# A change to a kernel

A Trainium2 kernel in raw Bass. Each change is traced through the code before it is run; then its result is given, and at the end why.

## The inputs

From the reference program:

~~~python
D_MODEL = 1024
BATCH = 1
SEQ = 512
DEPTH = 2
EPS = 1e-6
D_FF = 2816
RET_HEADS = 4
RET_DK = 128
RET_DV = 256
RET_QK = RET_HEADS * RET_DK
RET_V = RET_HEADS * RET_DV
RET_CHUNK = 128
ROPE_BASE = 10000.0
DIL_CONFIGS = ((128, 1), (512, 4), (2048, 16))
DIL_HEADS_PER_GROUP = 4
DIL_HEADS = DIL_HEADS_PER_GROUP * len(DIL_CONFIGS)
DIL_DH = 128
DIL_WIDTH = DIL_HEADS * DIL_DH
DIL_OUT = DIL_HEADS_PER_GROUP * DIL_DH
N_BUCKETS = 32
MAX_DISTANCE = 1024
NEG = -1e30
IN_SIZES = (RET_QK, RET_QK, RET_V, RET_V, DIL_WIDTH, DIL_WIDTH, DIL_WIDTH, D_MODEL, D_MODEL)
IN_WIDTH = sum(IN_SIZES)
IN_SPLITS = tuple(int(s) for s in np.cumsum(IN_SIZES)[:-1])
kernel_name = "hybrid_retention_dilated_macaron_encoder"
_drawn_inputs = setup_inputs
def setup_inputs(seed: int = 0) -> dict:
    key = jax.random.key(seed)
    ks = jax.random.split(key, 24)
    f32 = jnp.float32
    nrm = lambda k, shape, fan_in: jax.random.normal(k, shape, f32) * (fan_in ** -0.5)
    gain = lambda k, shape: 1.0 + 0.02 * jax.random.normal(k, shape, f32)
    decay_exp = (5.0 + jnp.arange(RET_HEADS, dtype=f32))[None, None, :] + \
        0.25 * jax.random.uniform(ks[9], (DEPTH, 2, RET_HEADS), f32)
    return {
        "x": jax.random.normal(ks[0], (BATCH, SEQ, D_MODEL), f32),
        "rel_bias": 0.2 * jax.random.normal(ks[1], (N_BUCKETS, DIL_HEADS), f32),
        "norm_ffn1": gain(ks[2], (DEPTH, D_MODEL)),
        "ffn1_gate": nrm(ks[3], (DEPTH, D_MODEL, D_FF), D_MODEL),
        "ffn1_up": nrm(ks[4], (DEPTH, D_MODEL, D_FF), D_MODEL),
        "ffn1_down": nrm(ks[5], (DEPTH, D_FF, D_MODEL), D_FF),
        "norm_mix": gain(ks[6], (DEPTH, D_MODEL)),
        "w_in": nrm(ks[7], (DEPTH, D_MODEL, IN_WIDTH), D_MODEL),
        "b_gate": 0.02 * jax.random.normal(ks[8], (DEPTH, 2 * D_MODEL), f32),
        "ret_decay_exp": decay_exp,
        "ret_norm": gain(ks[10], (DEPTH, RET_V)),
        "w_ret_o": nrm(ks[11], (DEPTH, RET_V, D_MODEL), RET_V),
        "dil_q_norm": gain(ks[12], (DEPTH, DIL_DH)),
        "dil_k_norm": gain(ks[13], (DEPTH, DIL_DH)),
        "w_dil_o": nrm(ks[14], (DEPTH, DIL_OUT, D_MODEL), DIL_OUT),
        "w_out": nrm(ks[15], (DEPTH, D_MODEL, D_MODEL), D_MODEL),
        "norm_ffn2": gain(ks[16], (DEPTH, D_MODEL)),
        "ffn2_gate": nrm(ks[17], (DEPTH, D_MODEL, D_FF), D_MODEL),
        "ffn2_up": nrm(ks[18], (DEPTH, D_MODEL, D_FF), D_MODEL),
        "ffn2_down": nrm(ks[19], (DEPTH, D_FF, D_MODEL), D_FF),
    }
def setup_inputs(seed=0):
    import zlib
    import numpy as np
    out = dict(_drawn_inputs(seed))
    spreads = {}
    factors = {'rel_bias': 3.463,
     'norm_ffn1': 3.932,
     'norm_mix': 2.862,
     'b_gate': 8.0,
     'ret_norm': 6.281,
     'dil_q_norm': 8.0,
     'dil_k_norm': 8.0,
     'norm_ffn2': 5.128}
    for name, (base, spread) in spreads.items():
        noise = np.random.default_rng([zlib.crc32(name.encode()), seed]).standard_normal(out[name].shape)
        drawn = base * np.exp(spread * noise) if base else spread * noise
        out[name] = __import__('jax').numpy.asarray(drawn.astype(out[name].dtype))
    for name, factor in factors.items():
        out[name] = (out[name] * factor).astype(out[name].dtype)
    return out
~~~

## The kernel

This version passes the check below. Parts that the changes do not touch are left out, as marked.

~~~python
import math
from typing import NamedTuple
import numpy as np
import concourse.bass as bass
from concourse import mybir
from contextlib import ExitStack
P = 128
SEQ, D_MODEL, DEPTH, D_FF = 512, 1024, 2, 2816
RET_HEADS, RET_DK, RET_DV = 4, 128, 256
DIL_GROUPS, DIL_HPG, DIL_DH = 3, 4, 128
N_BUCKETS, MAX_DISTANCE, EPS, NEG = 32, 1024, 1e-6, -1e30
KT = D_MODEL // P
NB = SEQ // P
C_RQ, C_RK, C_RV, C_RG = 0, 512, 1024, 2048
C_DQ, C_DK, C_DV, C_GR, C_GD = 3072, 4608, 6144, 7680, 8704
# ... lines 16 to 25 left out
TOK = SEQ // 2
# ... lines 27 to 33 left out
R_N = (0, 8, 16)
R_BG, R_RN, R_QN, R_KN, ROWS = 24, 40, 48, 49, 50
class Unit(NamedTuple):
    index: object
    slot: int
# ... lines 39 to 61 stand in the diff
    return Unit(layer * ITEMS_LAYER + FFN_ITEMS + loop * loop_units + fixed, fixed % 2,
                layer * turns(0, MIX_UNITS) + loop * turns(fixed, fixed + loop_units) + turns(0, fixed),
                layer * TILES_LAYER + FFN_TILES + loop * loop_tiles + sum(MIX_TILES[:fixed]), MIX_TILES[fixed - 1] if fixed else 8)
# ... lines 65 to 68 left out
def build(nc, x, rel_bias, rows_t, ffn1_gate, ffn1_up, ffn1_down, w_in,
# ... lines 70 to 73 left out
    ds = bass.ds
# ... lines 75 to 80 left out
    rows = "l (k p) c -> p l k c"
    win_v, reto_v, dilo_v, wout_v = (w.rearrange(rows, p=P) for w in (w_in, w_ret_o, w_dil_o, w_out))
# ... lines 83 to 86 left out
    with ctx:
        def sb(name, shape, dt=fp32):
            return ctx.enter_context(nc.sbuf_tensor(name, shape, dt))
        def sem(name):
            return ctx.enter_context(nc.semaphore(name))
# ... lines 92 to 94 left out
        w_hi, w_lo = ((r[:, 0:2048], r[:, 4096:6144]) for r in (ring_hi, ring_lo))
        xs = sb("xs", [P, KT, SEQ])
        h_hi = sb("h_hi", [P, KT, SEQ], f32r)
        h_lo = sb("h_lo", [P, KT, SEQ], f32r)
# ... lines 99 to 101 left out
        ret_v_hi = ring_hi[:, 2048:3072].rearrange("p (b n) -> p b n", n=RET_DV)
        r_b = sb("r_b", [P, SEQ])
# ... lines 104 to 121 left out
        ones = sb("ones", [P, 2])
# ... lines 123 to 126 left out
        work = sb("work", [P, 16, SEQ])
# ... lines 128 to 130 left out
        n_var, n_seed, n_a, n_b, r_col = (tiny(f"n_{k}") for k in ("var", "seed", "a", "b", "r"))
        t_var, t_seed, t_a, t_b, t_r = (tiny(f"t_{k}") for k in ("var", "seed", "a", "b", "r"))
# ... lines 133 to 138 left out
        PB = [ctx.enter_context(nc.psum_tensor(f"proj{i}", [P, SEQ], fp32)) for i in range(4)]
        AB = [ctx.enter_context(nc.psum_tensor(f"acc{i}", [P, SEQ], fp32)) for i in range(4)]
# ... lines 141 to 171 left out
        ret_v = work[:, 0:2, :].rearrange("p t (b n) -> p (t b) n", n=RET_DV)
        silu = work[:, 2:4, :]
        dil_v = work[:, 4:7, :].rearrange("p g (b n) -> p g b n", n=P)
# ... lines 175 to 182 left out
        ret_sq = [work[:, 9, :], work[:, 14, :]]
# ... lines 184 to 190 left out
        bias_in, decay_in, dist_in, params_in, rope_in = (
            sem(k) for k in ("bias_in", "decay_in", "dist_in", "params_in", "rope_in"))
        relb_one = sem("relb_one")
        first_hi = sem("first_hi")
        bias_mm, bias_evicted = sem("bias_mm"), sem("bias_evicted")
        bias_first = sem("bias_first")
# ... lines 197 to 203 stand in the diff
        gq_ready, h_hi_ready, h_lo_ready = sem("gq_ready"), sem("h_hi_ready"), sem("h_lo_ready")
        x_squared, ssq_added, norm_sum, norm_var = (sem(k) for k in ("x_squared", "ssq_added", "norm_sum", "norm_var"))
        norm_newton, norm_bcast = sem("norm_newton"), sem("norm_bcast")
        r_ready, rope_tables, r6_ready = sem("r_ready"), sem("rope_tables"), sem("r6_ready")
        gate_scaled, sig_ready, gated_ready, up_scaled = (sem(k) for k in ("gate_scaled", "sig_ready", "gated_ready", "up_scaled"))
# ... lines 209 to 217 left out
        swapped, rope_step, ret_v_ready, rg_scaled = (sem(k) for k in ("swapped", "rope_step", "ret_v_ready", "rg_scaled"))
        rg_sig, silu_ready, ret_s, ret_p, ret_pv = (sem(k) for k in ("rg_sig", "silu_ready", "ret_s", "ret_p", "ret_pv"))
        ret_o_read, ret_sum, ret_var, ret_newton, ret_bcast = (
            sem(k) for k in ("ret_o_read", "ret_sum", "ret_var", "ret_newton", "ret_bcast"))
        ret_sq_added, ret_qk_hi, ret_qk_lo, ret_pt_hi, ret_pt_lo, ret_v_hi_ready, ret_v_lo_ready = (
            sem(k) for k in ("ret_sq_added", "ret_qk_hi", "ret_qk_lo", "ret_pt_hi", "ret_pt_lo", "ret_v_hi_ready",
                             "ret_v_lo_ready"))
        ret_y, ret_hi, ret_lo = sem("ret_y"), sem("ret_hi"), sem("ret_lo")
        qk_var, qk_newton = sem("qk_var"), sem("qk_newton")
        qkv_read, qkv_copied, qk_squared, qk_reduced, qk_summed, k_scaled, qk_turned, qk_ready = (
            sem(k) for k in ("qkv_read", "qkv_copied", "qk_squared", "qk_reduced", "qk_summed", "k_scaled", "qk_turned", "qk_ready"))
        dil_s, dil_biased, dil_max, dil_exp, dil_p = (
            sem(k) for k in ("dil_s", "dil_biased", "dil_max", "dil_exp", "dil_p"))
        perm_in, st_spread, st_moved, st_step, st_exp, v_out, v_in = (
            sem(k) for k in ("perm_in", "st_spread", "st_moved", "st_step", "st_exp", "v_out", "v_in"))
# ... lines 233 to 239 left out
        def _(sp):
# ... lines 241 to 244 left out
            def slot(u, n=2048):
                return raw[:, u.slot:u.slot + 1, 0:n]
            def cols256(u, w, layer, col):
                v = slot(u).rearrange("p o (k c) -> p o k c", c=2 * P)
                load(u, [(v[:, :, k:k + 4, :], w[:, ds(layer, 1), k:k + 4, ds(col, 2 * P)]) for k in (0, 4)])
            def two_cols128(u, w, layer, col0, col1):
                v = slot(u).rearrange("p o (k c) -> p o k c", c=2 * P)
                load(u, [(v[:, :, :, 0:P], w[:, ds(layer, 1), :, ds(col0, P)]),
                         (v[:, :, :, P:2 * P], w[:, ds(layer, 1), :, ds(col1, P)])])
            def cols128(u, w, layer, col, kt):
# ... lines 255 to 268 stand in the diff
                sp.dma_start(place, w[:, ds(l, 1), 4 * half:4 * half + 4, q * GRP:(q + 1) * GRP]).then_inc(ffn_landed[which][half], 16)
# ... lines 270 to 273 left out
            def ffn(l, f):
# ... lines 275 to 305 left out
                for p in range(PAIRS):
# ... lines 307 to 312 left out
                    for g in (0, 1):
                        if q + g + 1 == GROUPS:
                            break
                        for piece, which, half in ((1, 0, 0), (2, 1, 0), (5, 0, 1), (6, 1, 1)):
# ... lines 317 to 331 stand in the diff
                    for b in range(NB):
# ... lines 333 to 447 left out
        def _(pe):
            def three(o, s_hi, s_lo, m_hi, m_lo, start, stop):
                pe.matmul(o, s_hi, m_hi, start=start, stop=False)
                pe.matmul(o, s_hi, m_lo, start=False, stop=False)
                return pe.matmul(o, s_lo, m_hi, start=False, stop=stop)
            def begin(u):
                pe.wait_ge(weights_lo, u.index + 1 + LO_CREDIT)
            def tile_cols(u, bank, t, fresh=None, width=2 * P, between={}):
                tile_of(w_hi[u.slot], w_lo[u.slot], bank, t, fresh, width, between)
            def tile_of(hi, lo, bank, t, fresh=None, width=2 * P, between={}):
                for k in range(KT):
                    for step in between.get(k, ()):
                        step()
                    if fresh is not None:
                        pe.wait_ge(h_lo_ready, 8 * fresh + k + 1 + FREE)
# ... lines 463 to 479 stand in the diff
                if N == 0:
                    pe.wait_ge(ones_set, 1)
                for b in range(NB):
                    last = pe.matmul(AB[0][:, b:b + 1], ssq[:, b * P:(b + 1) * P], ones[:, 0:1], start=True, stop=True)
                last.then_inc(norm_sum, 1)
            def spread(bank, col):
                for b in range(NB):
                    last = pe.matmul(bank[:, b * P:(b + 1) * P], col(b).to_broadcast([P, P]), ident[:, :],
                                     start=True, stop=True)
                return last
# ... lines 490 to 617 left out
            def dil_move(H, l):
                pe.wait_ge(perm_in, 16 * (l + 1))
                pe.wait_ge(st_spread, H + 1)
                pe.wait_ge(ret_o_read, 4 * H + 4)
                pe.matmul(AB[2][:, 32:64], to_block, sp_x[:, 0:32], start=True, stop=True)
                pe.matmul(AB[2][:, 0:32], to_tile, sp_x[:, 32:64], start=True, stop=True).then_inc(st_moved, 1)
            def dil_turn(H, i):
                pe.wait_ge(dil_p, 8 * H + 2 * i + 2)
                if i >= 2:
                    pe.wait_ge(dil_t_act, 4 * H + i - 1 + FREE)
                for c in range(4) if i else (1, 2, 3):
                    last = pe.transpose(AB[i % 2][:, c * P:(c + 1) * P], s_t[i][:, c * P:(c + 1) * P], ident[:, :])
# ... lines 630 to 636 stand in the diff
                pe.matmul(o, dil_v[:, 1, i, :], p[:, 2 * P:3 * P], start=i == 0, stop=False)
                pe.matmul(o, dil_v[:, 2, i, :], p[:, 3 * P:4 * P], start=False, stop=False)
            def dil_near(H):
# ... lines 640 to 643 left out
                for i in range(1, NB):
                    for c in (0, 1):
                        last = pe.matmul(o[:, 2 * i - 1:2 * i + 1], dil_v[:, 0, i - 1 + c, :], s_t[i][:, c * P:(c + 1) * P],
# ... lines 647 to 656 left out
            def ret_values(H, n, a):
                if a == 0:
                    pe.wait_ge(ret_v_lo_ready, 2 * H + 2)
                    pe.wait_ge(dil_lo, H + FREE)
                pe.wait_ge(ret_pt_lo, 4 * H + a + 1)
                for e in (0, 1):
                    c = (a % 2) * RET_DV + e * P
                    last = three(AB[2 + e][:, :], ret_v_hi[:, a, e * P:(e + 1) * P], v_lo[a // 2][:, c:c + P],
                                 pt_split(y_hi_flat, n, a), pt_split(y_lo_flat, n, a), a == 0, a == NB - 1)
                last.then_inc(ret_pv, 1)
            def qk_turn(H, i):
                x, bank = TURNS[i]
                if x % 2 or x == 0:
                    pe.wait_ge(k_scaled, 3 * H + x // 2 + 1)
                else:
                    pe.wait_ge(qkv_copied, 12 * H + 4 * (x // 2) + 4)
                if i == 0:
# ... lines 674 to 689 stand in the diff
                turn = lambda b: lambda: dil_turn(H - 1, b)
                values = lambda b: lambda: dil_values(H - 1, b)
                scores = lambda b: lambda: dil_scores(H - 1, b)
                near_values = lambda: dil_near(H - 1)
                kq = lambda i: lambda: qk_turn(H - 1, i)
                tile_cols(u, PB[0], 0, first, between={7: [kq(4), kq(5)]} if prev else {})
                bank_read(H - 1, 2, 1)
                tile_cols(u, PB[1], 1, between={4: [scores(0), scores(1)]} if prev else {5: [lambda: norm_sums(first)]})
# ... lines 698 to 778 stand in the diff
                    tile_cols(u, PB[t], t if at is None else at, width=width, between=between)
                def branch(u, M, t, k0, k1, col, between={}):
                    pe.wait_ge(mg_y, 2 * M + 2)
                    product(u, PB[2 + t], k0, k1, col, between)
                def product(u, bank, k0, k1, col, between={}):
                    for k in range(k0, k1):
# ... lines 785 to 787 left out
                        last = three(bank[:, :], w_hi[u.slot][:, c:c + P], w_lo[u.slot][:, c:c + P],
# ... lines 789 to 878 left out
        def _(act):
            def split(u, n=2048):
                act.wait_ge(raw_landed[u.slot], 32 * (u.turn + 1))
                act.wait_ge(tiles_done, u.tile - u.before + FIRST_CREDIT)
# ... lines 883 to 889 stand in the diff
                act.wait_ge(tiles_done, tile + 1 + FIRST_CREDIT)
            def gained_hi(N, m):
                act.activation(h_hi[:, m, :], xs[:, m, :], ACT.Copy,
                               scale=pars[N // 3][:, R_N[N % 3] + m:R_N[N % 3] + m + 1]).then_inc(h_hi_ready, 1)
# ... lines 894 to 1040 left out
            def dil_out(H, j):
                act.wait_ge(dil_pv, H + 1)
                act.activation(y_hi[:, ds(8 + j, 1), :], AB[3][:, :].unsqueeze(1), ACT.Copy).then_inc(dil_hi, 1)
            def swap_halves(H, i, tile):
# ... lines 1045 to 1049 left out
                act.activation(swap[0:64, :], PB[i][64:128, :], ACT.Copy).then_inc(swapped, 1)
                act.activation(swap[64:128, :], PB[i][0:64, :], ACT.Copy).then_inc(swapped, 1)
# ... lines 1052 to 1059 stand in the diff
                return (place[:, ds(2 * parts * n + parts * e, parts), :],
                        source.rearrange("p (h c) -> p h c", h=parts))
            def scores_hi(H, n, a):
                act.wait_ge(ret_p, 4 * H + a + 1 + FREE)
                if a >= 2:
                    act.wait_ge(ret_pv, 4 * H + a - 1)
                place, source = y_tile(n, a % 2, 1 + a // 2, ret_pt[a % 2])
# ... lines 1067 to 1078 stand in the diff
                for i in (0, 1):
                    c = (2 * g + i) * NB + b
                    act.activation(sq_out[:, i, 0:P], xs[:, 2 * g + i, b * P:(b + 1) * P], ACT.Square,
                                   accum_out=qk_ss[:, c:c + 1]).then_inc(qk_summed, 1)
            def qk_turned_copy(H, i):
                x, bank = TURNS[i]
# ... lines 1085 to 1091 left out
                    place, source = by_rank(place), source.rearrange("p (b g x) -> p b g x", b=NB, g=NG)
                act.activation(place, source, ACT.Copy,
# ... lines 1094 to 1102 stand in the diff
                    qk_turned_copy(H - 1, 4)
                swap_halves(H, 0, T)
                if prev:
                    qk_turned_copy(H - 1, 5)
                    rope_hi(H, n, 0)
# ... lines 1108 to 1174 stand in the diff
                    place, source = y_tile(n, e, 4, ret_og[e])
                    act.activation(place, source, ACT.Copy).then_inc(ret_hi, 1)
# ... lines 1177 to 1268 left out
        def _(dve):
            def split(u, n=2048):
                dve.wait_ge(weights_hi, u.index + 1)
                dve.tensor_tensor(w_lo[u.slot][:, 0:n], raw[:, u.slot, 0:n], w_hi[u.slot][:, 0:n].bitcast(fp32),
                                  ALU.subtract).then_inc(weights_lo, 1)
            def done(tile):
                dve.wait_ge(tiles_done, tile + 1 + FIRST_CREDIT)
# ... lines 1276 to 1279 left out
            def rsqrt(y, y0, a, b, var, counter, at):
                def step(i, ins):
                    ins.then_inc(counter, 1)
                    if i < 7:
                        dve.wait_ge(counter, at + i + 1)
                step(0, dve.tensor_scalar(y0.bitcast(mybir.dt.int32), var.bitcast(mybir.dt.int32), -0.5, float(0x5F3759DF), ALU.mult, ALU.add))
                step(1, dve.tensor_tensor(a, y0, y0, ALU.mult))
                step(2, dve.tensor_tensor(b, a, var, ALU.mult))
                step(3, dve.scalar_tensor_tensor(a, b, -10.0 / 3, b, ALU.add, ALU.mult))
                step(4, dve.scalar_tensor_tensor(b, a, 5.0, y0, ALU.add, ALU.mult))
                step(5, dve.scalar_tensor_tensor(a, b, -0.5 * 27 / 512, b, ALU.mult, ALU.mult))
                step(6, dve.tensor_tensor(y0, a, var, ALU.mult))
                step(7, dve.scalar_tensor_tensor(y, y0, 9.0 / 16, b, ALU.add, ALU.mult))
# ... lines 1293 to 1531 left out
            def dil_spread(H, l):
                dve.wait_ge(perm_in, 16 * (l + 1))
                dve.wait_ge(dil_exp, 8 * H + 8)
# ... lines 1535 to 1544 stand in the diff
                                          row_of.unsqueeze(2).to_broadcast([P, 2, 8, NB]), ALU.mult))
                step(2, dve.tensor_reduce(other.rearrange("p d k s -> p (d k s)"), sp_x.rearrange("p (n k) -> p n k", k=NB),
                                          axis=AX.X, op=ALU.add))
# ... lines 1548 to 1553 stand in the diff
                step(8, dve.tensor_tensor(den, w_x[:, 0], w_x[:, 1], ALU.add))
                step(9, dve.reciprocal(rden, den))
                step(10, dve.tensor_tensor(coef, e_x[:, 0], rden, ALU.mult))
# ... lines 1557 to 1559 left out
            def dil_out(H, j):
                dve.wait_ge(dil_hi, H + 1)
                dve.tensor_tensor(y_lo[:, ds(8 + j, 1), :], AB[3][:, :].unsqueeze(1),
                                  y_hi[:, ds(8 + j, 1), :].bitcast(fp32), ALU.subtract).then_inc(dil_lo, 1)
            def rope(H, i, between=()):
# ... lines 1565 to 1571 stand in the diff
            def rope_lo(H, n, i):
                hi, lo = (k_hi, k_lo) if i else (q_split(y_hi_flat, n), q_split(y_lo_flat, n))
                dve.wait_ge(ret_qk_hi, 2 * H + i + 1)
                dve.tensor_tensor(lo, xs[:, 6 + i, :], hi.bitcast(fp32), ALU.subtract).then_inc(ret_qk_lo, 1)
# ... lines 1576 to 1579 left out
            def qk_reduce(H, g):
                dve.wait_ge(qk_squared, 2 * H + g + 1)
                dve.tensor_reduce(qk_ss[:, 2 * g * NB:(2 * g + 2) * NB], sq_out.rearrange("p i (b n) -> p (i b) n", b=NB),
                                  axis=AX.X, op=ALU.add).then_inc(qk_reduced, 1)
# ... lines 1584 to 1593 left out
            def qk_factors(H, part):
                c = slice(0, 4 * NB) if part == 0 else slice(4 * NB, NQ)
                dve.wait_ge(qk_var, 4 * H + 2 * part + 2)
                rsqrt(q_y[:, c], q_seed[:, c], q_a[:, c], q_b[:, c], q_var[:, c], qk_newton, 18 * H + 9 * part)
                dve.wait_ge(qk_newton, 18 * H + 9 * part + 8)
# ... lines 1599 to 1605 stand in the diff
                for g in ((1,), (2,))[part]:
                    dve.wait_ge(qkv_copied, 12 * H + 4 * g + 4)
# ... lines 1608 to 1610 left out
            def scores_lo(H, n, a):
                dve.wait_ge(ret_pt_hi, 4 * H + a + 1)
                dve.tensor_tensor(pt_split(y_lo_flat, n, a), ret_pt[a % 2], pt_split(y_hi_flat, n, a).bitcast(fp32),
# ... lines 1614 to 1624 stand in the diff
                    dve.tensor_copy(r6[:, :].rearrange("p (t b) -> p t b", b=NB),
                                    r_col[:, :].unsqueeze(1).to_broadcast([P, 6, NB])).then_inc(r6_ready, 1)
# ... lines 1627 to 1635 left out
                if prev:
                    dil_softmax(H - 1, 0)
# ... lines 1638 to 1644 stand in the diff
                rope_lo(H, n, 0)
# ... lines 1646 to 1689 stand in the diff
                for e in (0, 1):
                    dve.tensor_tensor(ret_og[e], ret_og[e], AB[3][:, :], ALU.mult).then_inc(ret_y, 1)
# ... lines 1692 to 1700 left out
            def merge(l):
# ... lines 1702 to 1720 left out
                T = unit(l, MERGE_BASE).tile
# ... lines 1722 to 1727 left out
                dil_softmax(H, 2)
# ... lines 1729 to 1734 stand in the diff
                gate(T + 3, 0, 1)
# ... lines 1736 to 1894 left out
~~~

## The check

Each version is built for the chip and then run in the instruction-level simulator with its race detector on. The run must end, and the outputs must be finite and agree with the reference within bounds. A version can fail by a data race, a semaphore race, a deadlock, NaN or inf, wrong values, a read of memory that it has not written, or a refusal by the build. The simulator fills memory that was never written with NaN and refuses most reads of bytes that still belong to an earlier tile.

## Change 1, to the kernel above

~~~diff
--- before.py
+++ after.py
@@ -39,23 +39,26 @@
     turn: object
     tile: object
     before: int
-HEAD_TILES = [2, 4, 2, 4, 8, 4, 8, 4]
+HEAD_TILES = [2, 4, 4, 2, 4, 4, 4, 4]
 MERGE_TILES = [2, 1, 1, 1, 1, 2] + [2, 8, 2, 2, 2] * (KT // 2 - 1) + [8]
 MERGE_UNITS = len(MERGE_TILES)
 MIX_TILES = HEAD_TILES * RET_HEADS + MERGE_TILES
 MIX_UNITS = len(MIX_TILES)
 HEAD_BASE, MERGE_BASE = 0, len(HEAD_TILES) * RET_HEADS
-QKV_UNITS = [8 * n + 3 + i for n in range(RET_HEADS) for i in range(5)]
+QKV_UNITS = [8 * n + i for n in range(RET_HEADS) for i in (1, 2, 4, 5, 6, 7)]
 ITEMS_LAYER, TILES_LAYER = 2 * FFN_ITEMS + MIX_UNITS, 2 * FFN_TILES + sum(MIX_TILES)
 FIRST_CREDIT = 9
 FREE = 1
 LO_CREDIT = 2
-QKV = 3 * P
-QKV_PARTS = (((0, 0, 5),), ((0, 5, 8), (1, 0, 2)), ((1, 2, 6),), ((1, 6, 8), (2, 0, 3)), ((2, 3, 8),))
-QKV_WORDS = [sum(k1 - k0 for _, k0, k1 in parts) * QKV for parts in QKV_PARTS]
-QKV_DONE = (12, 24, 32)
+TOKEN_COLS = (((C_RV, 2, RET_DV), (C_DQ, 1, P)),
+              ((C_DK, 1, P), (C_DQ + 4 * P, 1, P), (C_DK + 4 * P, 1, P), (C_DV, 1, P)),
+              ((C_DQ + 8 * P, 1, P), (C_DK + 8 * P, 1, P), (C_DV + 4 * P, 1, P), (C_DV + 8 * P, 1, P)))
+WIDTHS = (3 * P, 4 * P, 4 * P)
+QKV_PARTS = ((0, 0, 5), (0, 5, 8), (1, 0, 4), (1, 4, 8), (2, 0, 4), (2, 4, 8))
+QKV_WORDS = [(k1 - k0) * WIDTHS[t] for t, k0, k1 in QKV_PARTS]
+QKV_DONE = (6, 16, 24)
 QKV_CREDIT = 4
-TURNS = ((2, 1), (0, 0), (1, 1), (3, 0), (4, 1), (5, 0))
+TURNS = ((2, 1), (0, 0), (1, 1), (3, 2), (4, 1), (5, 0))
 def unit(layer, fixed, loop=0, loop_units=0, loop_tiles=0):
     def turns(first, last):
         return sum(1 for i in range(first, last) if i % 2 == fixed % 2 and i not in QKV_UNITS)
@@ -197,7 +200,7 @@
         dstep, d_exp, d_log, decay_done = sem("dstep"), sem("d_exp"), sem("d_log"), sem("decay_done")
         bias_out, decay_out, bias_exp, decay_exp = (sem(k) for k in ("bias_out", "decay_out", "bias_exp", "decay_exp"))
         raw_landed = [sem("raw_landed0"), sem("raw_landed1")]
-        qkv_landed = [sem(f"qkv_landed{i}") for i in range(5)]
+        qkv_landed = [sem(f"qkv_landed{i}") for i in range(6)]
         ffn_landed = [[sem(f"ffn_landed{which}{half}") for half in (0, 1)] for which in (0, 1)]
         down_landed = sem("down_landed")
         weights_hi, weights_lo, tiles_done = sem("weights_hi"), sem("weights_lo"), sem("tiles_done")
@@ -255,14 +258,14 @@
                 v = slot(u, kt * P).rearrange("p o (k c) -> p o k c", c=P)
                 load(u, [(v[:, :, k:k + kt // 2, :], w[:, ds(layer, 1), k:k + kt // 2, ds(col, P)]) for k in (0, kt // 2)])
             def qkv_cols(u, layer, n, i):
-                v = slot(u, 15 * P).rearrange("p o (k s c) -> p o k s c", s=3, c=P)
+                t, k0, k1 = QKV_PARTS[i]
+                v = slot(u, QKV_WORDS[i]).rearrange("p o (k c) -> p o k c", c=WIDTHS[t])
                 sp.wait_ge(weights_lo, u.index + 1)
                 at = 0
-                for g, k0, k1 in QKV_PARTS[i]:
-                    for s, col in enumerate((C_DQ, C_DK, C_DV)):
-                        sp.dma_start(v[:, :, at:at + k1 - k0, s, :],
-                                     win_v[:, ds(layer, 1), k0:k1, ds(col + 4 * g * P + n * P, P)]).then_inc(qkv_landed[i], 16)
-                    at += k1 - k0
+                for col, blocks, step in TOKEN_COLS[t]:
+                    sp.dma_start(v[:, :, :, at:at + blocks * P],
+                                 win_v[:, ds(layer, 1), k0:k1, ds(col + n * step, blocks * P)]).then_inc(qkv_landed[i], 16)
+                    at += blocks * P
             def gate_up(l, f, which, half, q):
                 place = raw[:, which:which + 1, half * PIECE:(half + 1) * PIECE].rearrange("p o (k c) -> p o k c", c=GRP)
                 w = (gate_v, up_v)[which][f]
@@ -317,15 +320,16 @@
                             after(I + PROD * g + piece)
                             gate_up(l, f, which, half, q + g + 1)
             def head_units(l, n):
-                at = lambda k: unit(l, HEAD_BASE + k, n, 8, 36)
+                at = lambda k: unit(l, HEAD_BASE + k, n, 8, 28)
                 two_cols128(at(0), win_v, l, C_RQ + n * P, C_RK + n * P)
-                cols256(at(1), win_v, l, C_RV + n * RET_DV)
+                qkv_cols(at(1), l, n, 0)
                 sp.wait_ge(ret_p, 4 * (4 * l + n) + FREE)
                 sp.dma_start(raw[:, 2:3, BIASES:BIASES + DECAYS].rearrange("p o (c i) -> p o c i", i=P), decay_full[:, ds(4 * l + n, 1), :, :]).then_inc(decay_landed, 16)
-                cols256(at(2), win_v, l, C_RG + n * RET_DV)
-                for i in range(5):
-                    qkv_cols(at(3 + i), l, n, i)
-                sp.wait_ge(qkv_read, 12 * (4 * l + n) + 4 + QKV_CREDIT)
+                qkv_cols(at(2), l, n, 1)
+                cols256(at(3), win_v, l, C_RG + n * RET_DV)
+                for i in range(2, 6):
+                    qkv_cols(at(2 + i), l, n, i)
+                sp.wait_ge(qkv_read, 8 * (4 * l + n) + 4 + QKV_CREDIT)
                 sp.dma_start(v_rows, dil_v[:, 0, :, :]).then_inc(v_out, 16)
                 sp.wait_ge(v_out, 16 * (4 * l + n) + 16)
                 for half in (0, 1):
@@ -463,17 +467,13 @@
                     c = k * width + t * P
                     last = three(bank[:, :], hi[:, c:c + P], lo[:, c:c + P], h_hi[:, k, :], h_lo[:, k, :], k == 0, k == KT - 1)
                 last.then_inc(tiles_done, 1)
-            def tile_qkv(u, b, k0, k1, at):
+            def tile_tokens(u, bank, b, i):
+                t, k0, k1 = QKV_PARTS[i]
+                w, rows = WIDTHS[t], slice(b * P, (b + 1) * P)
                 for k in range(k0, k1):
-                    c, t = (at + k - k0) * QKV, slice(b * P, (b + 1) * P)
-                    last = three(PB[b][:, 0:QKV], h_hi[:, k, t], h_lo[:, k, t],
-                                 w_hi[u.slot][:, c:c + QKV], w_lo[u.slot][:, c:c + QKV], k == 0, k == KT - 1)
-                last.then_inc(tiles_done, 1)
-            def tile_tokens(u, bank, b):
-                for k in range(KT):
-                    c, t = k * 2 * P, slice(b * P, (b + 1) * P)
-                    last = three(bank[:, 0:2 * P], h_hi[:, k, t], h_lo[:, k, t],
-                                 w_hi[u.slot][:, c:c + 2 * P], w_lo[u.slot][:, c:c + 2 * P], k == 0, k == KT - 1)
+                    c = (k - k0) * w
+                    last = three(bank[:, 0:w], h_hi[:, k, rows], h_lo[:, k, rows],
+                                 w_hi[u.slot][:, c:c + w], w_lo[u.slot][:, c:c + w], k == 0, k == KT - 1)
                 last.then_inc(tiles_done, 1)
             def norm_sums(N):
                 pe.wait_ge(ssq_added, 3 * (N + 1))
@@ -630,7 +630,7 @@
                 last.then_inc(dil_t, 1)
             def dil_values(H, i):
                 if i == 0:
-                    pe.wait_ge(qkv_read, 12 * H + 12 + QKV_CREDIT)
+                    pe.wait_ge(qkv_read, 8 * H + 8 + QKV_CREDIT)
                     pe.wait_ge(ret_y, 4 * H + 2)
                 pe.wait_ge(dil_t_act, 4 * H + i + 1 + FREE)
                 o, p = AB[3][:, i * P:(i + 1) * P], s_t[i]
@@ -674,16 +674,18 @@
                     pe.wait_ge(dil_t_act, 4 * H + FREE)
                 elif i == 1:
                     pe.wait_ge(ret_var, H + 1)
+                elif i == 3:
+                    pe.wait_ge(ret_o_read, 4 * H + 4)
                 else:
-                    pe.wait_ge(qk_ready, 6 * H + i - 1)
+                    pe.wait_ge(qk_ready, 6 * H + (0, 0, 1, 0, 3, 2)[i])
                 for b in range(NB):
                     last = pe.transpose(AB[bank][:, b * P:(b + 1) * P], xs[:, x, b * P:(b + 1) * P], ident[:, :])
                 last.then_inc(qk_turned, 1)
             def bank_read(H, g, b):
-                pe.wait_ge(qkv_read, 12 * H + 4 * g + b + 1 + QKV_CREDIT)
+                pe.wait_ge(qkv_read, 8 * H + 4 * (g - 1) + b + 1 + QKV_CREDIT)
             def heads(l, n, prev, first=None):
                 H = 4 * l + n
-                at = lambda k: unit(l, HEAD_BASE + k, n, 8, 36)
+                at = lambda k: unit(l, HEAD_BASE + k, n, 8, 28)
                 u = at(0)
                 begin(u)
                 bank_read(H - 1, 2, 0)
@@ -698,81 +700,79 @@
                 u = at(1)
                 begin(u)
                 bank_read(H - 1, 2, 2)
-                tile_tokens(u, PB[2], 0)
+                tile_tokens(u, PB[2], 0, 0)
                 if first is not None:
                     norm_spread(first)
                 if prev:
                     dil_scores(H - 1, 2)
                     dil_scores(H - 1, 3)
                 bank_read(H - 1, 2, 3)
-                tile_tokens(u, PB[3], 1)
+                tile_tokens(u, PB[3], 1, 0)
                 pe.wait_ge(rope_step, 6 * H + 1)
-                tile_tokens(u, PB[0], 2)
+                tile_tokens(u, PB[0], 2, 0)
                 pe.wait_ge(rope_step, 6 * H + 4)
-                tile_tokens(u, PB[1], 3)
+                tile_tokens(u, PB[1], 3, 0)
+                if prev:
+                    dil_move(H - 1, l)
                 u = at(2)
                 begin(u)
-                pe.wait_ge(ret_v_ready, 4 * H + 1)
-                tile_cols(u, PB[2], 0, between={1: [lambda: dil_move(H - 1, l)], 6: [turn(0), turn(1)]} if prev else {})
-                pe.wait_ge(ret_v_ready, 4 * H + 2)
-                tile_cols(u, PB[3], 1, between={2: [turn(2), turn(3), values(0), values(1)], 6: [values(2), values(3), near_values]} if prev else {})
+                for b in range(NB):
+                    tile_tokens(u, PB[(b + 2) % 4], b, 1)
                 u = at(3)
                 begin(u)
-                pe.wait_ge(ret_v_ready, 4 * H + 3)
-                tile_qkv(u, 0, 0, 5, 0)
-                pe.wait_ge(ret_v_ready, 4 * H + 4)
-                tile_qkv(u, 1, 0, 5, 0)
-                pe.wait_ge(rg_scaled, 2 * H + 1)
-                tile_qkv(u, 2, 0, 5, 0)
-                pe.wait_ge(rg_scaled, 2 * H + 2)
-                tile_qkv(u, 3, 0, 5, 0)
+                pe.wait_ge(ret_v_ready, 4 * H + 1)
+                tile_cols(u, PB[2], 0, between={3: [turn(0), turn(1)]} if prev else {})
+                pe.wait_ge(ret_v_ready, 4 * H + 2)
+                tile_cols(u, PB[3], 1, between={1: [turn(2), turn(3), values(0), values(1)], 5: [values(2), values(3), near_values]} if prev else {})
                 u = at(4)
                 begin(u)
-                tile_qkv(u, 0, 5, 8, 0)
+                pe.wait_ge(ret_v_ready, 4 * H + 3)
+                tile_tokens(u, PB[0], 0, 2)
                 ret_scores(H, n, 0)
-                for b in range(1, NB):
-                    tile_qkv(u, b, 5, 8, 0)
+                pe.wait_ge(ret_v_ready, 4 * H + 4)
+                tile_tokens(u, PB[1], 1, 2)
+                pe.wait_ge(rg_scaled, 2 * H + 1)
+                tile_tokens(u, PB[2], 2, 2)
                 ret_scores(H, n, 1)
                 ret_values(H, n, 0)
-                for b in range(NB):
-                    bank_read(H, 0, b)
-                    tile_qkv(u, b, 0, 2, 3)
+                pe.wait_ge(rg_scaled, 2 * H + 2)
+                tile_tokens(u, PB[3], 3, 2)
+                u = at(5)
+                begin(u)
+                tile_tokens(u, PB[0], 0, 3)
                 ret_scores(H, n, 2)
                 ret_values(H, n, 1)
-                u = at(5)
-                begin(u)
-                tile_qkv(u, 0, 2, 6, 0)
-                tile_qkv(u, 1, 2, 6, 0)
+                tile_tokens(u, PB[1], 1, 3)
+                tile_tokens(u, PB[2], 2, 3)
                 ret_scores(H, n, 3)
                 ret_values(H, n, 2)
-                tile_qkv(u, 2, 2, 6, 0)
-                tile_qkv(u, 3, 2, 6, 0)
+                tile_tokens(u, PB[3], 3, 3)
                 ret_values(H, n, 3)
                 u = at(6)
                 begin(u)
                 for b in range(NB):
-                    tile_qkv(u, b, 6, 8, 0)
-                pe.wait_ge(ret_sq_added, H + 1)
-                pe.wait_ge(ret_p, 4 * H + 4 + FREE)
-                for b in range(NB):
-                    last = pe.matmul(AB[0][:, b:b + 1], ret_sq[0][:, b * P:(b + 1) * P], ones[:, 0:1],
-                                     start=True, stop=True)
-                last.then_inc(ret_sum, 1)
-                for b in range(NB):
                     bank_read(H, 1, b)
-                    tile_qkv(u, b, 0, 3, 2)
+                    tile_tokens(u, PB[b], b, 4)
+                    if b == 1:
+                        pe.wait_ge(ret_sq_added, H + 1)
+                        pe.wait_ge(ret_p, 4 * H + 4 + FREE)
+                        for c in range(NB):
+                            last = pe.matmul(AB[0][:, c:c + 1], ret_sq[0][:, c * P:(c + 1) * P], ones[:, 0:1],
+                                             start=True, stop=True)
+                        last.then_inc(ret_sum, 1)
                 u = at(7)
                 begin(u)
-                tile_qkv(u, 0, 3, 8, 0)
+                tile_tokens(u, PB[0], 0, 5)
+                pe.wait_ge(ret_newton, 8 * H + 8)
+                pe.wait_ge(ret_o_read, 4 * H + 4)
+                spread(AB[3], lambda b: t_r[:, b:b + 1]).then_inc(ret_bcast, 1)
                 qk_turn(H, 0)
-                tile_qkv(u, 1, 3, 8, 0)
-                pe.wait_ge(ret_newton, 8 * H + 8)
-                spread(AB[3], lambda b: t_r[:, b:b + 1]).then_inc(ret_bcast, 1)
+                tile_tokens(u, PB[1], 1, 5)
+                tile_tokens(u, PB[2], 2, 5)
                 qk_turn(H, 1)
                 qk_turn(H, 2)
-                tile_qkv(u, 2, 3, 8, 0)
                 qk_turn(H, 3)
-                tile_qkv(u, 3, 3, 8, 0)
+                tile_tokens(u, PB[3], 3, 5)
             def merge(l):
                 def gate(u, M, t, at=None, width=2 * P, between={}):
                     pe.wait_ge(mg_scaled, 2 * M + t + 1)
@@ -883,7 +883,7 @@
                 act.activation(w_hi[u.slot][:, 0:n], raw[:, u.slot, 0:n], ACT.Copy).then_inc(weights_hi, 1)
             def split_qkv(u, H, i):
                 n = QKV_WORDS[i]
-                act.wait_ge(qkv_landed[i], 48 * len(QKV_PARTS[i]) * (H + 1))
+                act.wait_ge(qkv_landed[i], 16 * len(TOKEN_COLS[QKV_PARTS[i][0]]) * (H + 1))
                 act.wait_ge(tiles_done, u.tile - u.before + FIRST_CREDIT)
                 act.activation(w_hi[u.slot][:, 0:n], raw[:, u.slot, 0:n], ACT.Copy).then_inc(weights_hi, 1)
             def done(tile):
@@ -1052,8 +1052,10 @@
             def rope_hi(H, n, i):
                 act.wait_ge(rope_step, 6 * H + 3 * i + 3)
                 act.activation(mg_hi[:, 1:2, :] if i else y_hi[:, ds(8 + n, 1), :], xs[:, 6 + i:7 + i, :], ACT.Copy).then_inc(ret_qk_hi, 1)
-            def ret_values(H, b, tile, bank):
-                done(tile)
+            def ret_values(H, b, tile):
+                bank = PB[(b + 2) % 4]
+                done(tile + QKV_DONE[0] + b)
+                act.activation(xs[:, 0, b * P:(b + 1) * P], bank[:, RET_DV:RET_DV + P], ACT.Copy).then_inc(qkv_copied, 1)
                 act.activation(ret_v[:, b, :], bank[:, 0:RET_DV], ACT.Copy, scale=r_col[:, b:b + 1]).then_inc(ret_v_ready, 1)
             def y_tile(n, e, parts, source):
                 place = y_hi[:, :, :].rearrange("p t (h c) -> p (t h) c", h=parts)
@@ -1067,12 +1069,16 @@
                 act.activation(place, source, ACT.Copy).then_inc(ret_pt_hi, 1)
             def qkv(H, g, b, tile):
                 done(tile + QKV_DONE[g] + b)
-                act.activation(xs[:, 2 * g:2 * g + 2, b * P:(b + 1) * P], PB[b][:, 0:2 * P].rearrange("p (i n) -> p i n", i=2),
-                               ACT.Copy).then_inc(qkv_copied, 1)
-                act.activation(dil_v[:, g, b, :], PB[b][:, 2 * P:3 * P], ACT.Copy,
-                               scale=r_col[:, b:b + 1]).then_inc(qkv_read, 1)
+                t = slice(b * P, (b + 1) * P)
+                if g == 1:
+                    act.activation(xs[:, 1:4, t], PB[b][:, 0:3 * P].rearrange("p (i n) -> p i n", i=3), ACT.Copy).then_inc(qkv_copied, 1)
+                    act.activation(dil_v[:, 0, b, :], PB[b][:, 3 * P:4 * P], ACT.Copy, scale=r_col[:, b:b + 1]).then_inc(qkv_read, 1)
+                else:
+                    act.activation(xs[:, 4:6, t], PB[b][:, 0:2 * P].rearrange("p (i n) -> p i n", i=2), ACT.Copy).then_inc(qkv_copied, 1)
+                    act.activation(dil_v[:, 1:3, b, :], PB[b][:, 2 * P:4 * P].rearrange("p (i n) -> p i n", i=2), ACT.Copy,
+                                   scale=r_col[:, b:b + 1]).then_inc(qkv_read, 1)
             def qk_square(H, g):
-                act.wait_ge(qkv_copied, 12 * H + 4 * g + 4)
+                act.wait_ge(qkv_copied, 12 * H + 8)
                 act.activation(sq_out, xs[:, 2 * g:2 * g + 2, :], ACT.Square).then_inc(qk_squared, 1)
             def qk_square_sum(H, g, b):
                 act.wait_ge(qkv_copied, 12 * H + 4 * g + b + 1)
@@ -1094,9 +1100,9 @@
                                scale=par[:, R_KN:R_KN + 1] if x % 2 else gq[:, 0:1]).then_inc(qk_ready, 1)
             def heads(l, n, prev, first=None):
                 H = 4 * l + n
-                at = lambda k: unit(l, HEAD_BASE + k, n, 8, 36)
+                at = lambda k: unit(l, HEAD_BASE + k, n, 8, 28)
                 T = at(0).tile
-                split(at(1))
+                split_qkv(at(1), H, 0)
                 if first is not None:
                     norm_copy(first)
                 if prev:
@@ -1108,67 +1114,63 @@
                     dil_exps(H - 1, 0)
                     dil_exps(H - 1, 1)
                 if first is not None:
-                    split(at(2))
+                    split_qkv(at(2), H, 1)
                 swap_halves(H, 1, T + 1)
                 if first is None:
-                    split(at(2))
+                    split_qkv(at(2), H, 1)
                 else:
                     rope_hi(H, n, 0)
-                ret_values(H, 0, T + 2, PB[2])
                 rope_hi(H, n, 1)
                 if prev:
                     dil_exps(H - 1, 2)
-                ret_values(H, 1, T + 3, PB[3])
-                if prev:
                     dil_exps(H - 1, 3)
-                ret_values(H, 2, T + 4, PB[0])
+                split(at(3))
                 if prev:
                     dil_factors(H - 1)
-                ret_values(H, 3, T + 5, PB[1])
-                split_qkv(at(3), H, 0)
+                for b in range(NB):
+                    ret_values(H, b, T)
+                split_qkv(at(4), H, 2)
                 if prev:
                     for i in range(NB):
                         dil_copy(H - 1, i)
-                    dil_out(H - 1, n - 1)
-                split_qkv(at(4), H, 1)
+                act.wait_ge(ret_v_ready, 4 * H + 4)
+                act.activation(ret_v_hi[:, :, :], ret_v, ACT.Copy).then_inc(ret_v_hi_ready, 1)
                 for e in (0, 1):
                     act.wait_ge(rope_step, 6 * H + 6)
                     act.wait_ge(rg_scaled, 2 * H + e + 1)
                     act.activation(work[:, 10 + e, :], silu[:, e, :], ACT.Sigmoid).then_inc(rg_sig, 1)
-                act.wait_ge(ret_v_ready, 4 * H + 4)
-                act.activation(ret_v_hi[:, :, :], ret_v, ACT.Copy).then_inc(ret_v_hi_ready, 1)
+                if prev:
+                    dil_out(H - 1, n - 1)
+                split_qkv(at(5), H, 3)
                 scores_hi(H, n, 0)
-                split_qkv(at(5), H, 2)
-                for b in range(NB):
-                    qkv(H, 0, b, T)
-                qk_square(H, 0)
                 scores_hi(H, n, 1)
+                split_qkv(at(6), H, 4)
+                qkv(H, 1, 0, T)
                 scores_hi(H, n, 2)
-                split_qkv(at(6), H, 3)
+                qkv(H, 1, 1, T)
+                qkv(H, 1, 2, T)
                 scores_hi(H, n, 3)
+                qkv(H, 1, 3, T)
                 act.wait_ge(ret_pv, 4 * H + 4)
                 for e in (0, 1):
                     act.activation(ret_sq[e], AB[2 + e][:, :], ACT.Square).then_inc(ret_o_read, 1)
-                qkv(H, 1, 0, T)
-                qkv(H, 1, 1, T)
+                qk_square(H, 0)
                 for e in (0, 1):
                     act.activation(ret_og[e], AB[2 + e][:, :], ACT.Copy,
                                    scale=par[:, ds(2 * n + R_RN + e, 1)]).then_inc(ret_o_read, 1)
-                qkv(H, 1, 2, T)
-                qkv(H, 1, 3, T)
+                split_qkv(at(7), H, 5)
                 act.wait_ge(qk_reduced, 2 * H + 1)
                 qk_square(H, 1)
-                split_qkv(at(7), H, 4)
                 split(at(8))
                 qkv(H, 2, 0, T)
                 qk_square_sum(H, 2, 0)
                 qk_turned_copy(H, 0)
                 qkv(H, 2, 1, T)
                 qk_square_sum(H, 2, 1)
+                qkv(H, 2, 2, T)
+                qk_square_sum(H, 2, 2)
                 qk_turned_copy(H, 1)
                 qk_turned_copy(H, 2)
-                qkv(H, 2, 2, T)
-                qk_square_sum(H, 2, 2)
                 qk_turned_copy(H, 3)
                 for e in (0, 1):
                     act.wait_ge(ret_y, 4 * H + 3 + e)
@@ -1535,10 +1537,11 @@
                 dve.tensor_tensor(sp_x.rearrange("p (d k n) -> p d k n", d=2, k=NB),
                                   st_flat.unsqueeze(2).to_broadcast([P, 2, NB, 8]),
                                   row_of.unsqueeze(3).to_broadcast([P, 2, NB, 8]), ALU.mult).then_inc(st_spread, 1)
-            def dil_combine(H):
-                def step(i, ins):
-                    ins.then_inc(st_step, 1)
-                    dve.wait_ge(st_step, 10 * H + i)
+            def dil_step(H, i, ins):
+                ins.then_inc(st_step, 1)
+                dve.wait_ge(st_step, 10 * H + i)
+            def dil_gather(H):
+                step = lambda i, ins: dil_step(H, i, ins)
                 dve.wait_ge(st_moved, H + 1)
                 step(1, dve.tensor_tensor(sp_x.rearrange("p (d n k) -> p d n k", d=2, k=NB),
                                           AB[2][:, 0:64].rearrange("p (d n k) -> p d n k", d=2, k=NB),
@@ -1548,6 +1551,8 @@
                 step(3, dve.tensor_tensor(top, st[:, :, 0, :], other[:, :, :, 0], ALU.max))
                 dve.tensor_tensor(e_x[:, 0], st[:, :, 0, :], top, ALU.subtract).then_inc(st_step, 1)
                 dve.tensor_tensor(e_x[:, 1], other[:, :, :, 0], top, ALU.subtract).then_inc(st_step, 1)
+            def dil_combine(H):
+                step = lambda i, ins: dil_step(H, i, ins)
                 dve.wait_ge(st_exp, H + 1)
                 dve.tensor_tensor(w_x[:, 0], e_x[:, 0], st[:, :, 1, :], ALU.mult).then_inc(st_step, 1)
                 step(7, dve.tensor_tensor(w_x[:, 1], e_x[:, 1], other[:, :, :, 1], ALU.mult))
@@ -1565,7 +1570,7 @@
                 dve.wait_ge(swapped, 4 * H + 2 * i + 2)
                 dve.tensor_tensor(rope_c, PB[i][:, :], cos_r[:, :], ALU.mult).then_inc(rope_step, 1)
                 for u in between:
-                    split(u)
+                    split(u, QKV_WORDS[1])
                 dve.tensor_tensor(swap, swap, sin_r[:, :], ALU.mult).then_inc(rope_step, 1)
                 dve.wait_ge(rope_step, 6 * H + 3 * i + 2)
                 dve.tensor_tensor(xs[:, 6 + i, :], rope_c, swap, ALU.add).then_inc(rope_step, 1)
@@ -1599,7 +1604,7 @@
                 dve.tensor_tensor(rqk[:, c], q_y[:, c], r6[:, c], ALU.mult).then_inc(qk_newton, 1)
                 dve.wait_ge(qk_newton, 18 * H + 9 * part + 9)
                 if part == 0:
-                    dve.wait_ge(qkv_copied, 12 * H + 4)
+                    dve.wait_ge(qkv_copied, 12 * H + 8)
                     qk = xs[:, 0:2, :].rearrange("p i (b n) -> p (i b) n", b=NB)
                     r = rqk[:, 0:2 * NB].unsqueeze(2).to_broadcast([P, 2 * NB, P])
                     dve.tensor_tensor(qk, qk, r, ALU.mult).then_inc(k_scaled, 1)
@@ -1614,11 +1619,11 @@
                                   ALU.subtract).then_inc(ret_pt_lo, 1)
             def heads(l, n, prev, first=None):
                 H = 4 * l + n
-                at = lambda k: unit(l, HEAD_BASE + k, n, 8, 36)
+                at = lambda k: unit(l, HEAD_BASE + k, n, 8, 28)
                 T = at(0).tile
                 if first is not None:
                     add_squares(first)
-                split(at(1))
+                split(at(1), QKV_WORDS[0])
                 if first is not None:
                     norm_factor(first)
                     dve.wait_ge(norm_newton, 8 * first + 8)
@@ -1638,7 +1643,7 @@
                     dil_softmax(H - 1, 1)
                 rope(H, 1, () if first is None else (at(2),))
                 if first is None:
-                    split(at(2))
+                    split(at(2), QKV_WORDS[1])
                 if prev:
                     dil_softmax(H - 1, 2)
                     dil_softmax(H - 1, 3)
@@ -1646,44 +1651,46 @@
                 rope_lo(H, n, 1)
                 if prev:
                     dil_spread(H - 1, l)
+                    dil_gather(H - 1)
+                split(at(3))
+                if prev:
                     dil_combine(H - 1)
                     for i in range(NB):
                         dil_scale(H - 1, i)
-                split(at(3), QKV_WORDS[0])
-                done(T + 6)
+                split(at(4), QKV_WORDS[2])
+                done(T + 10)
                 dve.tensor_tensor(silu[:, 0, :], PB[2][:, :], r_b[:, :], ALU.mult).then_inc(rg_scaled, 1)
-                done(T + 7)
-                dve.tensor_tensor(silu[:, 1, :], PB[3][:, :], r_b[:, :], ALU.mult).then_inc(rg_scaled, 1)
-                if prev:
-                    dil_out(H - 1, n - 1)
-                split(at(4), QKV_WORDS[1])
-                for e in (0, 1):
-                    dve.wait_ge(rg_sig, 2 * H + e + 1)
-                    dve.tensor_tensor(silu[:, e, :], silu[:, e, :], work[:, 10 + e, :], ALU.mult).then_inc(silu_ready, 1)
                 dve.wait_ge(ret_v_hi_ready, H + 1)
                 for a in (0, 2):
                     dve.tensor_tensor(v_lo[a // 2], work[:, a // 2, :],
                                       ret_v_hi[:, a:a + 2, :].rearrange("p b n -> p (b n)").bitcast(fp32),
                                       ALU.subtract).then_inc(ret_v_lo_ready, 1)
+                done(T + 11)
+                dve.tensor_tensor(silu[:, 1, :], PB[3][:, :], r_b[:, :], ALU.mult).then_inc(rg_scaled, 1)
+                if prev:
+                    dil_out(H - 1, n - 1)
                 dve.wait_ge(decay_landed, 16 * H + 16)
+                for e in (0, 1):
+                    dve.wait_ge(rg_sig, 2 * H + e + 1)
+                    dve.tensor_tensor(silu[:, e, :], silu[:, e, :], work[:, 10 + e, :], ALU.mult).then_inc(silu_ready, 1)
                 ret_decay(H, 0)
                 scores_lo(H, n, 0)
-                split(at(5), QKV_WORDS[2])
+                split(at(5), QKV_WORDS[3])
                 ret_decay(H, 1)
                 scores_lo(H, n, 1)
-                qk_reduce(H, 0)
+                split(at(6), QKV_WORDS[4])
                 ret_decay(H, 2)
                 scores_lo(H, n, 2)
-                split(at(6), QKV_WORDS[3])
                 ret_decay(H, 3)
                 scores_lo(H, n, 3)
+                qk_reduce(H, 0)
+                split(at(7), QKV_WORDS[5])
                 dve.wait_ge(ret_sum, H + 1)
                 dve.tensor_scalar(t_var[:, :], AB[0][:, 0:NB], 1.0 / RET_DV, EPS, ALU.mult, ALU.add).then_inc(ret_var, 1)
+                dve.wait_ge(ret_var, H + 1)
+                rsqrt(*(k[:, :] for k in (t_r, t_seed, t_a, t_b, t_var)), ret_newton, 8 * H)
                 qk_reduce(H, 1)
                 qk_vars(H, 0, l)
-                split(at(7), QKV_WORDS[4])
-                dve.wait_ge(ret_var, H + 1)
-                rsqrt(*(k[:, :] for k in (t_r, t_seed, t_a, t_b, t_var)), ret_newton, 8 * H)
                 qk_factors(H, 0)
                 split(at(8))
                 dve.wait_ge(ret_bcast, H + 1)
@@ -1729,6 +1736,7 @@
                 dil_softmax(H, 3)
                 dil_spread(H, l)
                 split(unit(l, MERGE_BASE + 3), 1024)
+                dil_gather(H)
                 dil_combine(H)
                 for i in range(NB):
                     dil_scale(H, i)
~~~

### Trace

1. The diff, hunk by hunk.
- Constants: `HEAD_TILES` becomes [2,4,4,2,4,4,4,4], sum 28. `QKV_PARTS` has six parts of widths 384, 512, 512. `QKV_DONE` becomes (6,16,24). Turn 3 moves from bank 0 to bank 2.
- Semaphores: `qkv_landed` grows from 5 to 6.
- SP: `qkv_cols` loads the blocks of `TOKEN_COLS`; `head_units` is reordered; `qkv_read` counts 8 per head.
- PE: `tile_tokens` takes a part; changed waits in `dil_values`, `qk_turn` and `bank_read`; `heads` is reordered over PB[0..3] and AB[0..3].
- ACT: `split_qkv` counts, `ret_values` also fills xs[:,0], `qkv` fills xs[1:4] or xs[4:6] plus `dil_v`; `heads` is reordered (`sq_out`, `work`, `ret_sq`).
- DVE: `dil_combine` is cut into `dil_gather` and `dil_combine`; `rope` splits 1920 or 1152 words; `heads` is reordered (`v_lo`, `silu`, `sq_out`, `qk_ss`, `t_*`).
- Merge: `dil_gather(H)` is called before `dil_combine(H)`.

2. Do the tile numbers agree? Units 0..7 start at T, T+2, T+6, T+10, T+12, T+16, T+20, T+24, and the next head at T+28. The second part of token tile 0 is unit 2 (T+6), of tile 1 unit 5 (T+16), of tile 2 unit 7 (T+24). That is `QKV_DONE`. DVE waits `done(T + 10)` and `done(T + 11)` for the gate tiles in PB[2] and PB[3], which is unit 3.

3. Do the word counts fit a slot? 5×384=1920, 3×384=1152, 4×512=2048; a slot is 2048. For t=0 there are two DMAs, so 32 per head; t=1 has four, 64; t=2 has four, 64. `16 * len(TOKEN_COLS[...]) * (H + 1)` matches each. The start flag `k == 0` falls in parts 0, 2 and 4, the stop in 1, 3 and 5, so each bank accumulates over both units.

4. Bank order. Unit 1 writes PB[2],PB[3],PB[0],PB[1] for b=0..3, and unit 2 uses `PB[(b + 2) % 4]`: the same. ACT `ret_values` reads columns 256:384 and then 0:256 of that bank, its last increment being `ret_v_ready`; ACT is strict FIFO by the Trainium skill's PSUM page, and PE waits 4H+1..4H+4 before reusing PB[2],PB[3],PB[0],PB[1]. Unit 4 on PB[2] and PB[3] waits `rg_scaled` 2H+1 and 2H+2. Unit 6 waits `bank_read(H, 1, b)` = 8H+b+1+4, reached by ACT's b-th group-1 copy. The next head's `bank_read(H - 1, 2, b)` = 8(H−1)+4+b+1+4, the b-th group-2 copy; at H=0 this is b+1, inside the credit of 4.

5. Do the values land where readers look? Tile 1 columns are k0, q1, k1, v0, put into xs[1],xs[2],xs[3] and `dil_v[:,0]`. Tile 2 gives xs[4],xs[5] and `dil_v[:,1:3]`. `qkv_copied` is 12H+4, +8, +12 after the three tiles; turn 0 (x=2) waits 12H+8, turn 4 (x=4) 12H+12, and x=0 goes through `k_scaled`. All three agree with the writers.

6. Are the turn banks free? Turn 2 (AB[1]) waits 6H+1, the copy of turn 0; turn 4 (AB[1]) waits 6H+3, the copy of turn 2; turn 5 (AB[0]) waits 6H+2, the copy of turn 1. Turn 3 on AB[2] waits `ret_o_read` 4H+4, the last ACT read of AB[2+e]. Its own copy precedes, on ACT, the `dil_exp` increments behind the next `st_spread` that `dil_move` waits for. Covered.

7. Does the new order deadlock? DVE `dil_gather` waits `st_moved`, which PE gives at the end of unit 1, before `begin(at(2))`; its `st_spread` is issued just before on DVE. ACT's sigmoid e=1 waits `rg_scaled` 2H+2, which needs T+11; that needs `dil_values`, whose `dil_t_act` comes from the `dil_copy` calls already issued. `dil_combine` needs `st_exp`, issued by ACT after `split(at(3))`, which needs only tiles through unit 1. No cycle is seen.

8. Sigmoid e=0 writes work[:,10] after only T+10, and `v_lo` is written before T+11, while `dil_values` may still read `s_t`. Earlier both stood behind `dil_out`. The places of `s_t` and `v_lo` are in lines left out, so no finding rests on this.

9. Now `sq_out`, one buffer shared by all three groups. Writers on ACT: `qk_square(H, 0)`, then `act.wait_ge(qk_reduced, 2 * H + 1)`, `qk_square(H, 1)`, `split(at(8))`, `qkv(H, 2, 0, T)`, `qk_square_sum(H, 2, 0)`. The last one writes `sq_out[:, i, 0:P]` for i=0,1. Reader on DVE: `qk_reduce(H, 1)`, which waits `qk_squared` 2H+2, reads the whole `sq_out` and increments `qk_reduced` to 2H+2. What holds `qk_square_sum(H, 2, 0)` until that read ends? Its body is the wait on `qkv_copied` 12H+9 followed directly by the two activations; by the line numbers nothing is hidden between. No printed ACT line in `heads` waits `qk_reduced` 2H+2.

10. Before the change an indirect chain did it: DVE ran `qk_reduce(H, 1)`, `qk_vars(H, 0, l)` and then `split(at(7), ...)`. PE could not begin unit 7 without that `weights_lo`, and ACT's `qkv(H, 2, 0)` waited for unit 7's first tile. So the read came before the write.

11. After the change DVE runs `qk_reduce(H, 0)`, `split(at(7), QKV_WORDS[5])`, the `ret_sum` wait, `ret_var`, the eight `rsqrt` steps, and only then `qk_reduce(H, 1)`. Take H=0: DVE's split of unit 7 raises `weights_lo`; PE passes `begin(u)`, runs `tile_tokens(u, PB[0], 0, 5)` and raises `tiles_done` for T+24. This stands before PE's `ret_newton` wait. ACT `done(T + 24)` passes, `qkv(0, 2, 0)` raises `qkv_copied` to 9, and the square writes `sq_out[:, 0, 0:128]` and `sq_out[:, 1, 0:128]`.

12. Could another chain close it? ACT's `split(at(8))` waits for tiles through unit 6 and for a raw load; the wait lines of `load` are left out, but the `weights_lo` increment for unit 7, and all earlier ones, precede `qk_reduce(H, 1)` on DVE, and unit 8's own split follows ACT's. `bank_read` in unit 6 needs only ACT's own group-1 copies. `ret_sum` and `ret_newton` are reached before the second reduce, and the first turned copy, which depends on `ret_bcast`, stands after the square sum on ACT. Nothing found puts the read first. The Trainium skill's overview says the engines are independent and synchronize only through semaphores, so DVE's read and ACT's write are unordered.

13. Weighing. The counts, banks and placements close. The `sq_out` write of group 2 against the DVE reduction of group 1 has lost its ordering in every head, first at H=0. On a bad schedule the sums for q1 and k1 of the first block are also wrong, but the race detector would report the pair first. The possible `work` and `v_lo` overlap of step 8 would be the same class. The forecast is a data race on `sq_out`.

Verdict before the run: it fails with a data race (chance of passing: 7 in 100).

### Result

The version failed with a data race.

~~~text
RaceCondition: Single-core race (core 0)
WRITE(work) without proper synchronization with prior op READ(work) which is DVE instruction #401, but this WRITE is only synchronized with DVE instructions through #391.
Prior Instruction I-13648 : DVE TensorReduce wait:S[qk_squared]>=2 out=[dt.float32@q_ss_set+8:[[24, 128], [1, 8]]] in=[dt.float32@work_set+6144:[[8192, 128], [128, 8], [1, 128]]] op=AluOpType.add axis=AxisListType.X  update:S[qk_reduced]++1
Current Instruction I-10586 : ACT Activation wait:S[qkv_copied]>=9 out=[dt.float32@work_set+6144:[[8192, 128], [1, 128]], dt.float32@q_ss_set+16:[[24, 128], [1, 1]]] in=[dt.float32@xs_set+2048:[[4096, 128], [1, 128]], 0, 1, 0] func=ActivationFunctionType.Square  update:S[qk_summed]++1
~~~

## Trying a fix

Steps 9 and 11 found this fault. The READ(work), I-13648, is `qk_reduce(H, 1)` at H=0; the WRITE(work), I-10586, is the i=0 activation of `qk_square_sum(H, 2, 0)`, both from offset 6144. ACT is ordered after DVE instructions only through #391, not #401. A repair must hold that first write for `qk_reduced` 2H+2.

~~~diff
--- before.py
+++ after.py
@@ -1164,4 +1164,5 @@
                 split(at(8))
                 qkv(H, 2, 0, T)
+                act.wait_ge(qk_reduced, 2 * H + 2)
                 qk_square_sum(H, 2, 0)
                 qk_turned_copy(H, 0)
~~~

`qk_reduced` reaches 2H+2 only when the second reduction has ended, and ACT's queue order puts the square sums of all blocks behind the wait. No cycle appears: the reduction needs `qk_squared` 2H+2, issued earlier on ACT, and `ret_sum`, which PE gives in unit 6. The main risk is a hidden second race: from H=1 the earlier `v_lo` and sigmoid writes of step 8 may overlap storage still read for the previous head. Chance of passing: 66 in 100.

The patched version passed the check.

The run confirms that `act.wait_ge(qk_reduced, 2 * H + 2)` closes the reported race and that no second fault shows in the simulator; the patched version was not run on a chip. It cures the fault. ACT gives up starting the group 2 squares while DVE may still be reducing, an overlap that the single `sq_out` buffer never allowed. Issuing `qk_reduce(H, 1)` before `split(at(7), QKV_WORDS[5])` would be another place, at the cost of part of the new DVE order.

## Why change 1 failed

The rule is that a buffer which one engine reads may be overwritten by another only behind a semaphore that follows the read. The Trainium skill's overview states that engines run in parallel and meet only at semaphores. Before the change the unit 7 `weights_lo` increment, issued after the reduction on DVE, gave that order indirectly. On a chip the overwrite could corrupt the sums: a real hazard.

The trace in hindsight. The forecast was right. Steps 9 to 11 decided it. Step 7 says "ACT's sigmoid e=1 waits `rg_scaled` 2H+2, which needs T+11", and that holds. Step 1 is wrong on one harmless point: `rope` splits only `QKV_WORDS[1]`, 1152 words; the 1920 words of `QKV_WORDS[0]` are split in `heads` by `split(at(1), QKV_WORDS[0])`. Step 8 rested on left-out lines for `s_t` and `v_lo`; the patched version does not touch that order and it passed, so the doubt closes for the simulator. Step 12's remark on `load` also rested on left-out lines, and the message settles it.

To carry over. When an instruction that raises a semaphore is moved ahead of the same engine's read of a shared buffer, check whether that semaphore was the only thing holding back another engine's next write to the buffer.
